# A change to a kernel

A Trainium2 kernel in raw Bass. Each change is traced through the code before it is run; then its result is given, and at the end why.

## The inputs

From the reference program:

~~~python
D_MODEL = 1024
BATCH = 1
SEQ = 128
DEPTH = 1
DEC_BATCH = 1
DEC_SEQ = 512
PAST_LEN = 128
GRID_W = 64
H_A = D_MODEL // 128
DK_A = 64
DV_A = 64
H_B = D_MODEL // 256
DQK_B = 64
DV_B = 128
A_QK = H_A * DK_A
A_V = H_A * DV_A
B_QK = H_B * 2 * DQK_B
B_V = H_B * DV_B
MIX_WIDTH = A_V + B_V
IN_SIZES = (A_QK, A_QK, A_V, A_V, 2 * H_A, 2 * H_A, B_QK, B_QK, B_V)
IN_COLS = 2 * A_QK + 2 * A_V + 4 * H_A + 2 * B_QK + B_V
CONV_K = 5
CHUNK = 64
Q_BLOCK = 128
D_FF = ((8 * D_MODEL // 3 + 127) // 128) * 128
N_MOD = 9
ROPE_THETA = 10000.0
ROPE_AXIS_DIM = DQK_B // 2
ROPE_PAIRS = ROPE_AXIS_DIM // 2
EPS = 1e-6
kernel_name = 'hybrid_deltanet_diffattn_prefix_dit_step'
~~~

The reference program's inputs, by name, type and shape:

~~~text
x_prompt: float32 [1, 128, 1024]
x_sample: float32 [1, 512, 1024]
cache_diff_k: float32 [1, 1, 128, 4, 2, 64]
cache_diff_v: float32 [1, 1, 128, 4, 128]
state_delta: float32 [1, 1, 2, 8, 64, 64]
c: float32 [1, 1024]
c_ctx: float32 [1024]
w_ada: float32 [1, 1024, 9216]
b_ada: float32 [1, 9216]
norm_ffn1: float32 [1, 1024]
w_ffn1_in: float32 [1, 1024, 5632]
w_ffn1_out: float32 [1, 2816, 1024]
norm_mix: float32 [1, 1024]
w_in: float32 [1, 1024, 3616]
conv_w: float32 [1, 5, 1536]
a_log: float32 [1, 2, 8]
dt_bias: float32 [1, 2, 8]
delta_norm: float32 [1, 64]
lambda_q1: float32 [1, 64]
lambda_k1: float32 [1, 64]
lambda_q2: float32 [1, 64]
lambda_k2: float32 [1, 64]
diff_norm: float32 [1, 128]
w_out: float32 [1, 1024, 1024]
norm_ffn2: float32 [1, 1024]
w_ffn2_in: float32 [1, 1024, 5632]
w_ffn2_out: float32 [1, 2816, 1024]
norm_final: float32 [1024]
~~~

## The kernel

This version passes the check below. Parts that the changes do not touch are left out, as marked.

~~~python
import math
from contextlib import ExitStack
import numpy as np
import concourse.bass as bass
from concourse import mybir
F32 = mybir.dt.float32
F32R = mybir.dt.float32r
ALU = mybir.AluOpType
ACT = mybir.ActivationFunctionType
AX = mybir.AxisListType
P = 128
D = 1024
KD = D // P
TC, TS = 128, 512
T = TC + TS
NT = T // P
HT = T // 2
DFF = 2816
NJ = DFF // P
HA, DK = 8, 64
HB = 4
NMOD = 9
CONV = 5
EPS = 1e-6
LAM_INIT = 0.8 - 0.6 * math.exp(-0.3 * 0)
LEVELS = [1, 2, 4, 8, 16, 32, 64]
COL_DEC = 2048
NDB = 4 * HA
COL_B = COL_DEC + NDB
SEGS = [(0, 0, 0, 0, TC), (1, 0, TC, TC, HT - TC), (1, 1, 0, HT, HT)]
ATT_UNITS = [(hb, 0, TC) for hb in range(HB)] + [(hb, q, P + TS) for hb in range(HB) for q in range(TC, T, P)]
NU = len(ATT_UNITS)
NORM_END = NU + 6
PE_T, DVE_T, ACT_T, POOL_T = 24, 23, 3, 10
MAKE_ORDER = [0, 1, 4, 2, 3]
MAKE_STAGES, MAKE_LAG = 26, 7
ROUNDS = [(2 * NT + 3 - c) // 4 for c in range(4)]
PE_C, DVE_C, POOL_C = 3, [6, 6, 5, 5], [2, 2, 3, 3]
ADA_MARKS = 14
def tile_of(step, d):
    return step if d == 0 else (0 if step == 0 else NT - step)
def norm_at(v):
    return divmod(v - 6, 4) if v >= 6 else (None, None)
def heads4_of(x, j):
    return x[:, :, 0:TC] if j == 0 else heads4(x[:, j - 1, TC:T], P)
def pick(x, j, *rest):
    if isinstance(j, int):
        return x[(slice(None), j) + rest]
    return x[(slice(None), bass.ds(j, 1)) + (rest or (slice(None),))].rearrange("p a b -> p (a b)")
def halves(x):
    return x.rearrange("p (a b) -> p a b", a=2)
def heads4(x, n):
    return x.rearrange("p (h n) -> p h n", n=n)
def spread(x, n):
    return x[:, :, None].broadcast_to([x.shape[0], x.shape[1], n])
N_IN, N_OUT = 2 * NJ, NJ
FFN_TILES = N_IN + N_OUT
TILE_FFN = [0, FFN_TILES + 28 + 8]
TILE_WIN = FFN_TILES
TILE_WBV = TILE_WIN + 24
TILE_WOUT = TILE_WIN + 28
PAIR = 2 * P
N_TILES = TILE_FFN[1] + FFN_TILES
CONST_NAMES = (["ident", "perm", "headones", "tri_f", "tri_b", "after", "before"] +
# ... lines 65 to 67 left out
    ident = np.eye(P)
# ... lines 69 to 73 left out
    after, before = (i[:, None] < i[None, :]) * 1.0, (i[:, None] > i[None, :]) * 1.0
    level, sides = [], []
    for b in LEVELS:
        half = (i // b) % 2
# ... lines 78 to 88 left out
N_SMALL = len(CONST_NAMES) * P
class Chain:
    def __init__(self, eng, sem):
        self.eng, self.sem, self.n, self.reg, self.m = eng, sem, 0, None, 0
    def link(self, ins):
        ins.then_inc(self.sem, 1)
        self.m += 1
        self.wait_back(0)
    def mark(self, ins):
        ins.then_inc(self.sem, 1)
        self.m += 1
    def wait_back(self, k):
        at = self.n + self.m - k
        self.eng.wait_ge(self.sem, at if self.reg is None else self.reg + at)
    def loop(self, i, per):
        self.n, self.m = self.n + self.m, 0
        self.reg, self.per = i * per, per
    def done(self, iters):
        assert self.m == self.per, (self.m, self.per)
        self.n, self.m, self.reg = self.n + iters * self.per, 0, None
def hybrid_step(nc, x_prompt, x_sample, cache_diff_k, cache_diff_v, state_delta, c, c_ctx, w_ada, b_ada,
# ... lines 110 to 113 left out
    with ctx:
        def sem(name):
            return ctx.enter_context(nc.semaphore(name))
        def holder(stack):
            return lambda name, shape, dt=F32: stack.enter_context(nc.sbuf_tensor(name, shape, dt))
# ... lines 119 to 132 left out
        ident = sb("ident", [P, P])
        ones_d = sb("ones_d", [P, P])
        cols_a = sb("cols_a", [P, 120])
        cols_b = sb("cols_b", [P, 62])
# ... lines 137 to 143 left out
        scratch = [sb(f"scratch{i}", [P, T]) for i in range(2)]
# ... lines 145 to 165 left out
        z_t = mb("z_t", [P, HB, T])
# ... lines 167 to 215 left out
        ps = ctx.enter_context(nc.psum_tensor("ps", [P, 8, 512], F32))
        def const(name):
            i = CONST_NAMES.index(name)
            return cst[:, i * P:(i + 1) * P]
        def over4(x):
            return x[:, None, :].broadcast_to([P, 4, P])
        def make_schedule():
            for at in range((2 * NT - 1) * MAKE_LAG + MAKE_STAGES):
                for u in range(2 * NT):
                    k = at - u * MAKE_LAG
                    if 0 <= k < MAKE_STAGES:
                        yield k, u % 4, u // 4, MAKE_ORDER[u // 2], u % 2
        w_landed = [sem(f"w_landed{i}") for i in range(2)]
        w_hi_ready, w_lo_ready, tile_done = sem("w_hi_ready"), sem("w_lo_ready"), sem("tile_done")
# ... lines 230 to 254 left out
            sem("att_" + n) for n in ("scores", "max", "exp", "weights", "turn", "turned", "pv", "out")]
        an_sq, an_mm, an_var, an_sd, an_rs, an_spread, an_tmp, an_hi, an_done = [
            sem("att_norm_" + n) for n in ("sq", "mm", "var", "sd", "rs", "spread", "tmp", "hi", "done")]
        kv_out, st_out, st_in, st_clear, y_out = sem("kv_out"), sem("st_out"), sem("st_in"), sem("st_clear"), sem("y_out")
        kv_turned, kv_copied = sem("kv_turned"), sem("kv_copied")
        t_pe, t_dve, t_act, t_pool = [[sem(f"make_t_{n}{c}") for c in range(4)] for n in ("pe", "dve", "act", "pool")]
        c_pe, c_dve, c_pool, c_act, o_added = [[sem(f"scan_{n}{b}") for b in range(4)]
                                               for n in ("pe", "dve", "pool", "act", "out")]
        o_pe, o_dve, o_act = sem("delta_out_pe"), sem("delta_out_dve"), sem("delta_out_act")
        o_normed, o_scaled, o_hi, o_lo = [sem("delta_out_" + n) for n in ("normed", "scaled", "hi", "lo")]
        y_scaled, y_turned = sem("y_scaled"), sem("y_turned")
        y_copied = [sem("y_copied_act"), sem("y_copied_dve")]
        block = ctx.enter_context(nc.Block())
        X_BASE = [0, 16]
        SEQ = [1, 3]
        ffn_w = [(w_ffn1_in, w_ffn1_out), (w_ffn2_in, w_ffn2_out)]
        win = w_in[0].rearrange("(k p) n -> p k n", p=P)
        def ada_load(eng, i, q, first=False):
            if not first:
                eng.wait_ge(ada_read, i * 2 + (q - 1))
            cols = slice(i * PAIR + 2 * KD * P, (i + 1) * PAIR + 2 * KD * P) if isinstance(i, int) else \
                bass.ds(i * PAIR + 2 * KD * P, PAIR)
            src = w_ada[0].rearrange("(k p) n -> p k n", p=P)[:, 4 * q:4 * q + 4, cols]
            eng.dma_start(ada_ffn[q][:].rearrange("p (k n) -> p k n", k=4), src).then_inc(ada_in[q], 16)
        @block.sync
        def _(sp):
            rows = [(0, b_ada[0].rearrange("(m p) -> m p", p=P)), (72, c.rearrange("a (m p) -> (a m) p", p=P)),
# ... lines 282 to 284 left out
                    (112, norm_final.rearrange("(m p) -> m p", p=P))]
            sp.dma_start(ident[:], consts[:, 0:P]).then_inc(small_in, 16)
            for at, src in rows:
                sp.dma_start(rows_a[at:at + src.shape[0], :], src).then_inc(small_in, 16)
# ... lines 289 to 295 left out
            for n in range(8):
# ... lines 297 to 300 left out
                sp.dma_start(ada_ring[n][:].rearrange("p (k n) -> p k n", k=KD),
                             ada_v[:, :, n * P:(n + 1) * P]).then_inc(ada_landed[n], 16)
            def w_load(n, s, src, first=False):
                if not first:
                    sp.wait_ge(w_lo_ready, n - 1)
                sp.dma_start(w_raw[s][:].rearrange("p (a b) -> p a b", a=src.shape[1]), src)\
                    .then_inc(w_landed[s], 16)
# ... lines 308 to 385 left out
        def _(act):
            own = Chain(act, act_own)
            def w_high(n, s, first=False):
                act.wait_ge(w_landed[s], n * 8 + (16 - 8 * s))
                if not first:
                    act.wait_ge(tile_done, n - 1)
                nc.scalar.copy(w_hi[s][:], w_raw[s][:]).then_inc(w_hi_ready, 1)
            def square_of(k, seq, after):
                if after is not None:
                    act.wait_ge(x_updated, after + k + 1)
                if seq * 8 + k >= 2:
                    act.wait_ge(sq_added, seq * 8 + k - 1)
                nc.scalar.activation(square[k % 2][:], x_t[:, k, :], ACT.Square).then_inc(sq_ready, 1)
            def norm(seq, spread=True):
                act.wait_ge(var_ready, seq + 1)
                nc.scalar.activation(tok_rs[:, 0:NT], tok_rs[:, 0:NT], ACT.Sqrt).then_inc(sd_ready, 1)
                if spread:
                    act.wait_ge(spread_mm, seq + 1)
                    nc.scalar.copy(halves(rstd[:]), ps[:, 2:4, 0:HT]).then_inc(rstd_ready, 1)
            def load_root_table():
                nc.scalar.activation(root_dummy[:], ident[:, 0:1], ACT.Sqrt)
            def modulate(nth):
                act.wait_ge(scales_ready, nth + 1)
                for k in range(KD):
                    act.wait_ge(hn_ready, nth * 8 + k + 1)
                    if k >= 2:
                        act.wait_ge(h_ready, nth * 8 + k - 1)
                    for grp, a, b in ((0, 0, TC), (1, TC, T)):
                        ins = nc.scalar.activation(square[k % 2][:, a:b], scratch[k % 2][:, a:b], ACT.Identity,
                                                   bias=mods[:, 24 * nth + k, grp:grp + 1],
                                                   scale=scales[:, nth, k, grp:grp + 1])
                    ins.then_inc(hf_ready, 1)
# ... lines 418 to 469 left out
            def to_conv(m, k):
                w_high(m + (TILE_WIN + 1), 1 - k)
                act.wait_ge(tile_done, m + (TILE_WIN + 1))
                for grp, half, col, tok, ln in SEGS:
                    a = 2 + tok + 2 * grp
                    ins = nc.scalar.copy(pick(pre, m, slice(a, a + ln)), ps[:, 2 * k + half, col:col + ln])
                ins.then_inc(proj_out, 1)
            def from_conv(m, k):
                act.wait_ge(conv_ready, m + 1)
                nc.scalar.activation(pick(pre, m, slice(0, TC)), conv_acc[k][:, 0:TC], ACT.Silu)
                nc.scalar.activation(pick(pre, m, slice(TC, T)), conv_acc[k][:, TC + 2:T + 2], ACT.Silu)\
                    .then_inc(conv_silu, 1)
# ... lines 482 to 543 left out
            def weights_out(v):
                nk = ATT_UNITS[v][2]
                act.wait_ge(s_turn, v + 1)
                if v >= 1:
                    act.wait_ge(s_pv, v)
                if nk == P:
                    nc.scalar.copy(att_wt[:, 0:P], ps[:, 4, 0:P]).then_inc(s_turned, 1)
                else:
                    nc.scalar.copy(att_wt[:, 0:512], ps[:, 4, :])
                    nc.scalar.copy(att_wt[:, 512:T], ps[:, 5, 0:P]).then_inc(s_turned, 1)
# ... lines 554 to 567 left out
            for v in range(NORM_END):
# ... lines 569 to 573 left out
                if k == 0:
                    act.wait_ge(s_out, 4 * j + 4)
                    nc.scalar.activation(heads4(square[0][:, 0:512], P), heads4_of(att_q, j), ACT.Square).then_inc(an_sq, 1)
                if k == 1:
                    act.wait_ge(an_var, j + 1)
                    nc.scalar.activation(tok_rs[:, 0:4], tok_rs[:, 0:4], ACT.Sqrt).then_inc(an_sd, 1)
                if k == 3:
                    act.wait_ge(an_tmp, j + 1)
                    nc.scalar.copy(heads4_of(h_hi[1], j), heads4(scratch[0][:, 0:512], P)).then_inc(an_hi, 1)
            act.wait_ge(an_done, 5)
            act.wait_ge(kv_out, 32)
            for i in range(2 * NT):
                act.wait_ge(kv_turned, i + 1)
                nc.scalar.copy((k_tok, v_tok)[i % 2][:, i // 2, :], ps[:, 4 + i % 4, :]).then_inc(kv_copied, 1)
            for k, c, r, t, g in make_schedule():
                if k == 0:
# ... lines 590 to 592 left out
                        for h in range(4):
                            q = 8 * d + 4 * g + h
                            ins = nc.scalar.activation(x[:, h, :], const(m), ACT.Copy, scale=beta[:, t, q:q + 1])
                        ins.then_inc(t_act[c], 1)
                if k == 3:
                    act.wait_ge(t_dve[c], r * DVE_T + 3)
                    nc.scalar.activation(x_w[c][:], x_w[c][:], ACT.Exp).then_inc(t_act[c], 1)
            for c in range(4):
                act.wait_ge(t_pe[c], ROUNDS[c] * PE_T)
            w_high(TILE_WOUT, 0)
            for s in range(NT):
                for b in range(4):
                    act.wait_ge(c_dve[b], s * DVE_C[b] + 1)
                    if s >= 1:
                        act.wait_ge(o_added[b], s)
                    for h in range(4):
                        q = 8 * (b // 2) + 4 * (b % 2) + h
                        ins = nc.scalar.activation(oq[b][:, h * DK:(h + 1) * DK], ps[:, 4 + b, 256 + h * DK:256 + (h + 1) * DK],
                                                   ACT.Copy, scale=egc[:, tile_of(s, b // 2), q:q + 1])
                    ins.then_inc(c_act[b], 1)
            for b in range(4):
                act.wait_ge(o_added[b], NT)
            for t in range(NT):
                nc.scalar.activation(sq_o[t], o_acc[:, t, :], ACT.Square).then_inc(o_act, 1)
            act.wait_ge(o_dve, 1)
            nc.scalar.activation(o_sum[:], o_sum[:], ACT.Sqrt).then_inc(o_act, 1)
            for t in range(NT):
                act.wait_ge(o_scaled, t + 1)
                nc.scalar.copy(h_hi[0][:, :, t * P:(t + 1) * P], heads4(scratch[t % 2][:, 0:512], P)).then_inc(o_hi, 1)
            load_root_table()
            for m in range(8):
                w_high(TILE_WOUT + m + 1, (m + 1) % 2)
                square_of(m, 2, 8)
            norm(2)
            modulate(2)
            act.wait_ge(st_out, 64)
            ffn(1)
            norm(3, spread=False)
            act.wait_ge(tokrs_ready, 4)
            for i in range(0, 2 * NT, 2):
                t, q = i % NT, i // NT
                act.wait_ge(y_turned, i + 1)
# ... lines 635 to 637 left out
        def _(dve):
            own = Chain(dve, dve_own)
            def w_low(n, s):
                dve.wait_ge(w_hi_ready, n + 1)
                nc.vector.tensor_tensor(w_lo[s][:], w_raw[s][:], w_hi[s][:].bitcast(F32), ALU.subtract)\
                    .then_inc(w_lo_ready, 1)
            def add_square(k, seq):
                dve.wait_ge(sq_ready, seq * 8 + k + 1)
                if k == 0:
                    if seq >= 1:
                        dve.wait_ge(mean_mm, seq)
                    nc.vector.tensor_copy(sumsq[:], square[0][:]).then_inc(sq_added, 1)
                else:
                    dve.wait_ge(sq_added, seq * 8 + k)
                    nc.vector.tensor_tensor(sumsq[:], sumsq[:], square[k % 2][:], ALU.add).then_inc(sq_added, 1)
            def norm(seq):
                dve.wait_ge(mean_mm, seq + 1)
                nc.vector.tensor_scalar(tok_rs[:, 0:NT], ps[:, 0, 0:NT], EPS, None, ALU.add).then_inc(var_ready, 1)
                dve.wait_ge(sd_ready, seq + 1)
                nc.vector.reciprocal(tok_rs[:, 0:NT], tok_rs[:, 0:NT]).then_inc(tokrs_ready, 1)
            def modulate(nth):
                if nth >= 1:
                    dve.wait_ge(mods_ready, NJ + nth)
                nc.vector.scalar_tensor_tensor(scales[:, nth], mods[:, 24 * nth + 8:24 * nth + 16, :], 1.0,
                                               spread(cols_a[:, 88 + 8 * nth:96 + 8 * nth], 2),
                                               op0=ALU.add, op1=ALU.mult).then_inc(scales_ready, 1)
                for k in range(KD):
                    dve.wait_ge(hf_ready, nth * 8 + k + 1)
                    hi, lo = h_hi[k // 4][:, k % 4, :], h_lo[k // 4][:, k % 4, :]
                    own.link(nc.vector.tensor_copy(hi, square[k % 2][:]))
                    nc.vector.tensor_tensor(lo, square[k % 2][:], hi.bitcast(F32), ALU.subtract).then_inc(h_ready, 1)
            def update_x(m, banks, gate):
                for grp, half, col, tok, ln in SEGS:
                    ins = nc.vector.scalar_tensor_tensor(x_t[:, m, tok:tok + ln], ps[:, banks + half, col:col + ln],
                                                         mods[:, gate * KD + m, grp:grp + 1], x_t[:, m, tok:tok + ln],
                                                         op0=ALU.mult, op1=ALU.add)
                ins.then_inc(x_updated, 1)
# ... lines 675 to 688 left out
            def ada_part(i, q, acc, ks=None):
                ks = ks or range(4 * q, 4 * q + 4)
                dve.wait_ge(ada_in[q], i * 16 + 16)
                if ks[0] == 4:
                    dve.wait_ge(ada_read, i * 2 + 1)
                ins = ada_terms(acc, ada_ffn[q], ks, 4 * q, 4 * q + 3)
                if ins is not None:
                    ins.then_inc(ada_read, 1)
            def mods_of(i, bank, n):
                m = i * 2 + 2 * KD
                at = slice(m, m + 2 * n) if isinstance(i, int) else bass.ds(m, 2 * n)
                nc.vector.tensor_tensor(mods[:, at, :], ps[:, bank, 400:400 + 4 * n].rearrange("p (m a) -> p m a", a=2),
                                        spread(cols_a[:, at], 2), ALU.add).then_inc(mods_ready, 1)
# ... lines 702 to 772 left out
            def ada_setup(i):
                dve.wait_ge(ada_wide_in[i], 16)
                ada_terms(ada_wide_acc[i], ada_wide[i], range(KD), 0, KD - 1).then_inc(ada_wide_read, 1)
# ... lines 776 to 813 left out
            def l2_mean(i):
                dve.wait_ge(l2_mm, i + 1)
                if i >= 2:
                    dve.wait_ge(l2_done, i - 1)
                nc.vector.tensor_scalar(halves(scratch[i % 2][:]), ps[:, 4:6, 0:HT], EPS, None, ALU.add).then_inc(l2_var, 1)
            def l2_scale(i):
                dve.wait_ge(l2_sd, i + 1)
                own.link(nc.vector.reciprocal(scratch[i % 2][:], scratch[i % 2][:]))
                nc.vector.scalar_tensor_tensor(pre[:, i, 0:T], pre[:, i, 0:T], DK ** -0.5 if i < 4 else 1.0,
                                               scratch[i % 2][:], op0=ALU.mult, op1=ALU.mult).then_inc(l2_done, 1)
            def rotate(r):
                dst = q_b[:, r % 4, TC:T] if r < 4 else k_all[:, r % 4, TC:T]
                dve.wait_ge(rot_mm, r + 1)
                own.link(nc.vector.tensor_tensor(rot_sin[r % 2][:, 0:TS], ps[:, 7, :], rope_sb[:, TS:2 * TS], ALU.mult))
                dve.wait_ge(rot_cos, r + 1)
                nc.vector.tensor_tensor(dst, rot_sin[r % 2][:, 0:TS], conv_acc[r % 2][:, 0:TS], ALU.add).then_inc(rot_done, 1)
# ... lines 830 to 872 left out
            def att_max(v, m):
                nk = ATT_UNITS[v][2]
                dve.wait_ge(s_mm, 2 * v + m + 1)
                src = ps[:, 2 * m, 0:P] if nk == P else ps[:, 2 * m:2 * m + 2, 0:HT]
                own.link(nc.vector.tensor_reduce(att_s[:, v % 2, 6 + m:7 + m], src, AX.X if nk == P else AX.XY, ALU.max))
                nc.vector.tensor_scalar(att_s[:, v % 2, m:m + 1], att_s[:, v % 2, 6 + m:7 + m], -DK ** -0.5, None,
                                        ALU.mult).then_inc(s_max, 1)
            def att_weights(v):
                nk, a = ATT_UNITS[v][2], att_s[:, v % 2, :]
                dve.wait_ge(s_exp, 2 * v + 2)
                own.link(nc.vector.reciprocal(a[:, 4:6], a[:, 2:4]))
                own.link(nc.vector.tensor_tensor(a[:, 5:6], a[:, 5:6], lam_t[:, 4:5], ALU.mult))
                own.link(nc.vector.tensor_scalar(att_v[:, 0:nk], att_p[v % 2][1][:, 0:nk], a[:, 5:6], None, ALU.mult))
                if v >= 2:
                    dve.wait_ge(s_turn, v - 1)
                nc.vector.scalar_tensor_tensor(att_w[v % 2][:, 0:nk], att_p[v % 2][0][:, 0:nk], a[:, 4:5], att_v[:, 0:nk],
                                               op0=ALU.mult, op1=ALU.subtract).then_inc(s_wts, 1)
            def att_out(v):
                hb, q0, nk = ATT_UNITS[v]
                dve.wait_ge(s_pv, v + 1)
                nc.vector.tensor_copy(att_q[:, hb, q0:q0 + P], ps[:, 6, 0:P]).then_inc(s_out, 1)
# ... lines 894 to 921 left out
            def where(s, b):
                d, g = b // 2, b % 2
                return d, g, tile_of(s, d), 8 * d + 4 * g
            for k, c, r, t, g in make_schedule():
# ... lines 926 to 950 left out
                if n >= 1 and part == 1:
                    dve.wait_ge(t_pe[c], pe0 + 9 + 3 * (n - 1))
                    dve.wait_ge(t_pool[c], r * POOL_T + 4 + n)
                    nc.vector.tensor_tensor(t_all[:, t, g, :], t_all[:, t, g, :], ps[:, bank, :],
                                            ALU.subtract).then_inc(t_dve[c], 1)
                if n >= 0 and part == 2 and n < 6:
                    dve.wait_ge(t_pe[c], pe0 + 7 + 3 * n)
                    nc.vector.tensor_tensor(t_cols[c][:], heads4(ps[:, bank, :], P), over4(const(f"sides{n + 1}")),
                                            ALU.mult).then_inc(t_dve[c], 1)
            def scan_a(s, b):
                d, g, t, q = where(s, b)
                dve.wait_ge(c_pe[b], s * PE_C + 1)
                nc.vector.tensor_tensor(heads4(r_s[b][:], DK), heads4(ps[:, 4 + b, 0:256], DK),
                                        spread(egc[:, t, q:q + 4], DK), ALU.mult).then_inc(c_dve[b], 1)
                dve.wait_ge(c_dve[b], s * DVE_C[b] + 1)
                nc.vector.tensor_tensor(r_s[b][:], v_tok[:, t, g * 256:g * 256 + 256], r_s[b][:],
                                        ALU.subtract).then_inc(c_dve[b], 1)
            def one_p(s, b):
                d, g, t, q = where(s, b)
                if s == 0:
                    for c in range(2):
                        dve.wait_ge(t_pe[c], ROUNDS[c] * PE_T)
                nc.vector.tensor_tensor(p_one[b][:], heads4(p_all[:, t, g, :], P), over4(const(("tri_f", "tri_b")[d])),
                                        ALU.mult).then_inc(c_dve[b], 1)
            def scan_b(s, b):
                d, g, t, q = where(s, b)
                dve.wait_ge(c_pe[b], s * PE_C + 2)
                nc.vector.tensor_tensor(heads4(u_s[b][:], DK), heads4(ps[:, 4 + b, 0:256], DK),
                                        spread(beta[:, t, q:q + 4], DK), ALU.mult).then_inc(c_dve[b], 1)
            def scan_c(s, b):
                d, g, t, q = where(s, b)
                S = st[0 if s == 0 else 1]
                if s == 1:
                    dve.wait_ge(st_in, 64)
                dve.wait_ge(c_pe[b], s * PE_C + 3)
                for h in range(4):
                    cc, e = h // 2, h % 2
                    rows, cols = slice(e * DK, e * DK + DK), slice(e * DK, e * DK + DK)
                    ins = nc.vector.scalar_tensor_tensor(
                        S[rows, d, 2 * g + cc, cols], S[rows, d, 2 * g + cc, cols], gl[rows, t, q + h:q + h + 1],
                        ps[rows, 4 + b, cc * P + e * DK:cc * P + e * DK + DK], op0=ALU.mult, op1=ALU.add)
                ins.then_inc(c_dve[b], 1)
                nc.vector.tensor_tensor(oq[b], oq[b], ps[:, 4 + b, 256:512], ALU.add).then_inc(c_dve[b], 1)
            for s in range(NT):
                for stage, slots in ((scan_a, 4), (one_p, 2), (scan_b, 4), (scan_c, 4)):
                    for b in range(slots):
                        stage(s, b)
            w_low(TILE_WOUT, 0)
            for t in range(NT):
                dve.wait_ge(o_act, t + 1)
                own.link(nc.vector.tensor_reduce(o_sum[:, t, :], heads4(sq_o[t], DK), AX.X, ALU.add))
            nc.vector.tensor_scalar(o_sum[:], o_sum[:], 1.0 / DK, EPS, ALU.mult, ALU.add).then_inc(o_dve, 1)
            dve.wait_ge(o_act, NT + 1)
            own.link(nc.vector.reciprocal(o_sum[:], o_sum[:]))
            for t in range(NT):
                nc.vector.tensor_tensor(heads4(o_acc[:, t, :], DK), heads4(o_acc[:, t, :], DK),
                                        spread(o_sum[:, t, :], DK), ALU.mult).then_inc(o_normed, 1)
            def o_gate(t):
                dve.wait_ge(o_pe, t + 1)
                if t >= 2:
                    dve.wait_ge(o_lo, t - 1)
                nc.vector.scalar_tensor_tensor(heads4(scratch[t % 2][:, 0:512], P), heads4(ps[:, t % 4, :], P),
                                               cols_b[:, 60:61], z_t[:, :, t * P:(t + 1) * P],
                                               op0=ALU.mult, op1=ALU.mult).then_inc(o_scaled, 1)
            o_gate(0)
            for t in range(NT):
                if t + 1 < NT:
                    o_gate(t + 1)
                dve.wait_ge(o_hi, t + 1)
                nc.vector.tensor_tensor(h_lo[0][:, :, t * P:(t + 1) * P], heads4(scratch[t % 2][:, 0:512], P),
                                        h_hi[0][:, :, t * P:(t + 1) * P].bitcast(F32), ALU.subtract).then_inc(o_lo, 1)
            for m in range(8):
                w_low(TILE_WOUT + m + 1, (m + 1) % 2)
                dve.wait_ge(tile_done, TILE_WOUT + m + 1)
                update_x(m, 2 * (m % 2), 5)
                add_square(m, 2)
            norm(2)
            modulate(2)
            ffn(1)
            norm(3)
            dve.wait_ge(tokrs_ready, 4)
            for i in range(1, 2 * NT, 2):
# ... lines 1033 to 1037 left out
        def _(pool):
            own = Chain(pool, pool_own)
            def scale_x(nth, seq):
                pool.wait_ge(rstd_ready, seq + 1)
                for k in range(KD):
                    if k >= 2:
                        pool.wait_ge(hf_ready, nth * 8 + k - 1)
                    nc.gpsimd.tensor_tensor(scratch[k % 2][:], x_t[:, k, :], rstd[:], ALU.mult).then_inc(hn_ready, 1)
            scale_x(0, 0)
            scale_x(1, 1)
            pool.wait_ge(tile_done, FFN_TILES)
            for a in (0, TC + 2, T + 4):
                nc.gpsimd.memset(pre[:, :, a:a + 2], 0.0).then_inc(pads_set, 1)
            nc.gpsimd.memset(ones_1[:], 1.0).then_inc(pads_set, 1)
            pool.wait_ge(mix_in, 16 * 11)
            pool.wait_ge(conv_silu, 12)
            for r in range(8):
                pool.wait_ge(proj_out, 17 + r)
                src = q_b[:, r % 4, TC:T] if r < 4 else k_b[:, r % 4, TC:T]
                if r >= 2:
                    pool.wait_ge(rot_done, r - 1)
                nc.gpsimd.tensor_tensor(conv_acc[r % 2][:, 0:TS], src, rope_sb[:, 0:TS], ALU.mult).then_inc(rot_cos, 1)
            pool.wait_ge(an_done, 5)
            pool.wait_ge(kv_out, 32)
            nc.gpsimd.memset(st[0][:], 0.0).then_inc(st_clear, 1)
            nc.gpsimd.memset(st[1][:], 0.0).then_inc(st_clear, 1)
            pool.wait_ge(kv_copied, 2 * NT)
            nc.gpsimd.memset(o_acc, 0.0).then_inc(st_clear, 1)
            for k, c, r, t, g in make_schedule():
                tt, dve0, pool0 = heads4(t_all[:, t, g, :], P), r * DVE_T, r * POOL_T
                if k == 2:
                    pool.wait_ge(t_act[c], r * ACT_T + 2)
                    nc.gpsimd.tensor_tensor(tt_cols[c][:], tt_cols[c][:], m_t[c][:], ALU.add).then_inc(t_pool[c], 1)
                if k == 4:
                    pool.wait_ge(t_act[c], r * ACT_T + 3)
                    pool.wait_ge(t_pool[c], pool0 + 1)
                    nc.gpsimd.tensor_tensor(tt_cols[c][:], tt_cols[c][:], x_w[c][:], ALU.mult).then_inc(t_pool[c], 1)
                if k == 6:
                    pool.wait_ge(t_dve[c], dve0 + 4)
                    nc.gpsimd.tensor_tensor(tt, m_t[c][:], over4(const("level0")), ALU.mult).then_inc(t_pool[c], 1)
                if k == 7:
                    pool.wait_ge(t_pool[c], pool0 + 3)
                    nc.gpsimd.tensor_tensor(tt, over4(const("ident")), tt, ALU.subtract).then_inc(t_pool[c], 1)
                if k >= 8 and k % 3 == 2 and k < 24:
                    n = (k - 5) // 3
                    if n == 1:
                        pool.wait_ge(t_pool[c], pool0 + 4)
                    else:
                        pool.wait_ge(t_dve[c], dve0 + 8 + 3 * (n - 2))
                    nc.gpsimd.tensor_tensor(tt_cols[c][:], tt, over4(const(f"sides{n}")), ALU.mult).then_inc(t_pool[c], 1)
            for c in range(4):
                pool.wait_ge(t_dve[c], ROUNDS[c] * DVE_T)
            def add_out(s, b):
                t, g = tile_of(s, b // 2), b % 2
                pool.wait_ge(c_dve[b], (s + 1) * DVE_C[b])
                out = o_acc[:, t, g * 256:g * 256 + 256]
                if b >= 2 and s == 0:
                    pool.wait_ge(o_added[b - 2], 1)
                elif b >= 2 or s >= 3:
                    pool.wait_ge(o_added[(b + 2) % 4], min(s, NT - s))
                nc.gpsimd.tensor_tensor(out, out, oq[b], ALU.add).then_inc(o_added[b], 1)
            pool.wait_ge(st_clear, 3)
            for s in range(NT):
                for b in range(4):
                    t, g = tile_of(s, b // 2), b % 2
                    if s >= 1:
                        pool.wait_ge(c_pe[b], (s - 1) * PE_C + 2)
                    nc.gpsimd.tensor_tensor(t_one[b][:], heads4(t_all[:, t, g, :], P), over4(const(("tri_f", "tri_b")[b // 2])),
                                            ALU.mult).then_inc(c_pool[b], 1)
                for b in range(4):
# ... lines 1108 to 1110 left out
                    if s >= 1:
                        pool.wait_ge(c_pe[b], s * PE_C)
                    nc.gpsimd.tensor_tensor(heads4(kg[b], DK), heads4(k_tok[:, t, g * 256:g * 256 + 256], DK),
                                            spread(ekg[:, t, 8 * d + 4 * g:8 * d + 4 * g + 4], DK), ALU.mult)\
# ... lines 1115 to 1120 left out
            scale_x(2, 2)
        @block.tensor
        def _(pe):
            def product(out, k0, weights, x_parts, start, stop):
                hi, lo = weights
                xh, xl = x_parts
                nc.tensor.matmul(out, lo, xh, start=start, stop=False)
                nc.tensor.matmul(out, hi, xl, start=False, stop=False)
                return nc.tensor.matmul(out, hi, xh, start=False, stop=stop)
            def dense(s, banks, per_k=None):
                for k in range(KD):
                    if per_k is not None:
                        pe.wait_ge(h_ready, per_k + k + 1)
                    w = (w_hi[s][:, k * P:(k + 1) * P], w_lo[s][:, k * P:(k + 1) * P])
                    for half in range(2):
                        x = [h[k // 4][:, k % 4, half * HT:half * HT + HT] for h in (h_hi, h_lo)]
                        ins = product(ps[:, banks + half, 0:HT], k, w, x, k == 0, k == KD - 1)
                return ins
            def mean(seq):
                pe.wait_ge(sq_added, 8 * (seq + 1))
                for t in range(NT):
                    ins = nc.tensor.matmul(ps[:, 0, t:t + 1], sumsq[:, t * P:(t + 1) * P], ones_d[:, 0:1], start=True, stop=True)
                ins.then_inc(mean_mm, 1)
            def spread_rs(seq):
                pe.wait_ge(tokrs_ready, seq + 1)
                for t in range(NT):
                    for a, b in ((t * P, min(t * P + P, HT)), (max(t * P, HT), t * P + P)):
                        if a < b:
                            bank, at = 2 + a // HT, a % HT
                            ins = nc.tensor.matmul(ps[:, bank, at:at + b - a], tok_rs[:, t:t + 1].broadcast_to([P, P]),
                                                   ident[:, a - t * P:b - t * P], start=True, stop=True)
                ins.then_inc(spread_mm, 1)
            def ada(tile, out):
                for a in range(KD):
                    ins = nc.tensor.matmul(out, tile[:, a * P:(a + 1) * P], cond[:, a, :], start=(a == 0), stop=(a == KD - 1))
                ins.then_inc(ada_used, 1)
            def ada_sum(bank, at, acc):
                for u in range(2):
                    for g in range(2):
                        c = at + 2 * u + g
                        ins = nc.tensor.matmul(ps[:, bank, c:c + 1], acc[:, g * PAIR + u * P:g * PAIR + (u + 1) * P],
                                               ones_col[:], start=True, stop=True)
                ins.then_inc(ada_summed, 1)
            def ffn(f):
                base, J = TILE_FFN[f], NJ * f
                def hidden(j, par, first):
                    pe.wait_ge(w_lo_ready, j * 2 + (base + 1))
                    if not first:
                        pe.wait_ge(silu_ready, j + (J - 1))
                    dense(0, 4 * par, 16 * f if first and par == 0 else None).then_inc(tile_done, 1)
                    pe.wait_ge(w_lo_ready, j * 2 + (base + 2))
                    if not first:
                        pe.wait_ge(act_ready, j + (J - 1))
                    if f == 0 and (par == 1 or not first):
                        pe.wait_ge(ada_read, j * 2)
                        ada_sum(4 * par + 2, 400, ada_acc)
                    dense(1, 4 * par + 2).then_inc(tile_done, 1)
                def down(n, s, j, mm_wait, start, stop, hf, before_last=None):
                    pe.wait_ge(w_lo_ready, n + 1)
# ... lines 1180 to 1211 left out
                    def last_pair():
                        pe.wait_ge(ada_read, 2 * NJ)
                        ada_sum(6, 400, ada_acc)
# ... lines 1215 to 1256 left out
            def values(q):
                s = q % 2
                for kk in range(2):
                    k = 2 * q + kk
                    w = [x[s][:, kk * 512:kk * 512 + 512] for x in (w_hi, w_lo)]
                    for t in range(NT):
                        hh, hl = [h[k // 4][:, k % 4, t * P:(t + 1) * P] for h in (h_hi, h_lo)]
                        out = ps[:, t, :]
                        nc.tensor.matmul(out, hl, w[0], start=(k == 0), stop=False)
                        nc.tensor.matmul(out, hh, w[1], start=False, stop=False)
                        ins = nc.tensor.matmul(out, hh, w[0], start=False, stop=(k == KD - 1))
                ins.then_inc(tile_done, 1)
            def gates():
                pe.wait_ge(gate_split, 2)
                for half in range(2):
                    for k in range(KD):
                        x = [h[k // 4][:, k % 4, half * HT:half * HT + HT] for h in (h_hi, h_lo)]
                        w = [g[:, k * NDB:(k + 1) * NDB] for g in (gate_hi, gate_lo)]
                        ins = product(ps[0:NDB, 4 + half, 0:HT], k, w, x, k == 0, k == KD - 1)
                ins.then_inc(gate_mm, 1)
            def gates_turn():
                pe.wait_ge(gate_copied, 1)
                for t in range(NT):
                    ins = nc.tensor.transpose(ps[:, 6, t * NDB:(t + 1) * NDB], gate_fm[:, t * P:(t + 1) * P],
                                              ident[0:NDB, 0:NDB])
                ins.then_inc(gate_mm, 1)
            def decays():
                pe.wait_ge(sc_dve, 3)
                pe.wait_ge(pads_set, 4)
                for lhs, at, cols in ((const("tri_f"), 0, slice(0, 8)), (const("tri_b"), 40, slice(8, 16)),
                                      (ones_1[:], 80, slice(0, 16))):
                    n = NT * (cols.stop - cols.start)
                    ins = nc.tensor.matmul(ps[:, 6, at:at + n].rearrange("p (t n) -> p t n", t=NT), lhs, g_t[:, :, cols],
                                           start=True, stop=True)
                ins.then_inc(sc_pe, 1)
# ... lines 1292 to 1346 left out
            def turn(v):
                nk = ATT_UNITS[v][2]
                pe.wait_ge(s_wts, v + 1)
                if v >= 1:
                    pe.wait_ge(s_turned, v)
                for kt in range(nk // P):
                    ins = nc.tensor.transpose(ps[:, 4 + kt // 4, (kt % 4) * P:(kt % 4 + 1) * P], att_w[v % 2][:, kt * P:(kt + 1) * P],
                                              ident[:])
                ins.then_inc(s_turn, 1)
            def weigh(v):
                hb, q0, nk = ATT_UNITS[v]
                pe.wait_ge(s_turned, v + 1)
                if v >= 1:
                    pe.wait_ge(s_out, v)
                for kt in range(nk // P):
                    vals = cv_tok[:, hb * P:(hb + 1) * P] if nk > P and kt == 0 else v_b[:, kt, hb * P:(hb + 1) * P]
                    ins = nc.tensor.matmul(ps[:, 6, 0:P], vals, att_wt[:, kt * P:(kt + 1) * P],
                                           start=(kt == 0), stop=(kt == nk // P - 1))
                ins.then_inc(s_pv, 1)
# ... lines 1366 to 1402 left out
            def qk(t, g, h, which):
                rows = slice((h % 2) * DK, (h % 2) * DK + DK)
                return pre[rows, which + 2 * g + h // 2, t * P:(t + 1) * P]
            def products(t, g, c, bank, which, e):
                for h in (e, e + 2):
                    ins = nc.tensor.matmul(ps[:, bank, h * P:(h + 1) * P], qk(t, g, h, 4), qk(t, g, h, which),
                                           start=True, stop=True)
                ins.then_inc(t_pe[c], 1)
            def four(c, op):
                for h in range(4):
                    ins = op(ps[:, 2 * c, h * P:(h + 1) * P], h)
                ins.then_inc(t_pe[c], 1)
# ... lines 1415 to 1452 left out
            def scan_a(s, b):
# ... lines 1454 to 1459 left out
                else:
                    pe.wait_ge(c_dve[b], s * DVE_C[b])
                if s == 1:
                    pe.wait_ge(st_in, 64)
# ... lines 1464 to 1469 left out
            def scan_b(s, b):
                pe.wait_ge(c_dve[b], s * DVE_C[b] + 2)
                pe.wait_ge(c_act[b], s + 1)
                pe.wait_ge(c_pool[b], s * POOL_C[b] + 1)
                for h in range(4):
                    ins = nc.tensor.matmul(ps[:, 4 + b, h * DK:(h + 1) * DK], t_one[b][:, h, :],
                                           r_s[b][:, h * DK:(h + 1) * DK], start=True, stop=True)
                ins.then_inc(c_pe[b], 1)
            def scan_c(s, b):
                pe.wait_ge(c_dve[b], (s + 1) * DVE_C[b] - 2)
                pe.wait_ge(c_pool[b], (s + 1) * POOL_C[b])
                for cc in range(2):
                    nc.tensor.matmul(ps[:, 4 + b, cc * P:(cc + 1) * P], kg[b][:, cc * P:(cc + 1) * P],
                                     u_s[b][:, cc * P:(cc + 1) * P], start=True, stop=True)
                for h in range(4):
                    ins = nc.tensor.matmul(ps[:, 4 + b, 256 + h * DK:256 + (h + 1) * DK], p_one[b][:, h, :],
                                           u_s[b][:, h * DK:(h + 1) * DK], start=True, stop=True)
                ins.then_inc(c_pe[b], 1)
            for s in range(NT):
                for stage in (scan_a, scan_b, scan_c):
                    for b in range(4):
                        stage(s, b)
            for t in range(NT):
                pe.wait_ge(o_normed, t + 1)
                if t >= 4:
                    pe.wait_ge(o_scaled, t - 3)
                for a in range(4):
                    ins = nc.tensor.transpose(ps[:, t % 4, a * P:(a + 1) * P], o_acc[:, t, a * P:(a + 1) * P], ident[:])
                ins.then_inc(o_pe, 1)
            pe.wait_ge(o_lo, NT)
            for m in range(2):
                pe.wait_ge(w_lo_ready, TILE_WOUT + m + 1)
                dense(m, 2 * m).then_inc(tile_done, 1)
            with pe.Fori(0, 3) as i:
                for k in range(2):
                    pe.wait_ge(w_lo_ready, i * 2 + (TILE_WOUT + 3 + k))
                    pe.wait_ge(x_updated, i * 2 + (8 + 1 + k))
                    dense(k, 2 * k).then_inc(tile_done, 1)
            mean(2)
            spread_rs(2)
            ffn(1)
            pe.wait_ge(x_updated, X_BASE[1] + 8)
# ... lines 1512 to 1522 left out
_INS = ['x_prompt', 'x_sample', 'cache_diff_k', 'cache_diff_v', 'state_delta', 'c', 'c_ctx', 'w_ada', 'b_ada',
# ... lines 1524 to 1526 left out
_OUTS = [(1, TC, D), (1, TS, D), (TC, HB * P), (TC, HB * P), (2, HA, DK, DK)]
def kernel(**inputs):
# ... lines 1529 to 1533 left out
    for name in _INS + ["consts", "rope"]:
        a = np.ascontiguousarray(tables[name] if name in tables else inputs[name])
        arrays[f"in_{name}"] = a
        args.append(nc.dram_tensor(f"in_{name}", a.shape, F32, kind="ExternalInput").ap())
    for i, shape in enumerate(_OUTS):
        args.append(nc.dram_tensor(f"out_{i}", shape, F32, kind="ExternalOutput").ap())
# ... lines 1540 to 1545 left out
~~~

## The check

Each version is built for the chip and then run in the instruction-level simulator with its race detector on. The run must end, and the outputs must be finite and agree with the reference within bounds. A version can fail by a data race, a semaphore race, a deadlock, NaN or inf, wrong values, a read of memory that it has not written, or a refusal by the build. The simulator fills memory that was never written with NaN and refuses most reads of bytes that still belong to an earlier tile. The race detector takes semaphore waits and drains, with what follows from them, as order. Queue order serves between TensorE's matmuls and transposes, except in the row-tile case below; on another engine it does not order a compute instruction's write after an earlier compute instruction's read, whatever the distance. It also counts as data races, when nothing orders them, two engines on one PSUM bank and 32-partition quadrant, reads included; two matmuls from different row tiles of one tiling mode into one bank and quadrant; and two Pool instructions in which different Q7 cores both read or both write the same 16 partitions, the cores being counted from each operand's start partition. A wait on an engine's compute instruction covers its earlier compute instructions. Most reads of SBUF or PSUM bytes last written under another tensor's name are refused, padding included.

## Change 1, to the kernel above

~~~diff
--- before.py
+++ after.py
@@ -33,6 +33,8 @@
 NORM_END = NU + 6
 PE_T, DVE_T, ACT_T, POOL_T = 24, 23, 3, 10
 MAKE_ORDER = [0, 1, 4, 2, 3]
+OUT_ORDER = [0, 2, 3, 1, 4]
+OUT_EARLY = 3
 MAKE_STAGES, MAKE_LAG = 26, 7
 ROUNDS = [(2 * NT + 3 - c) // 4 for c in range(4)]
 PE_C, DVE_C, POOL_C = 3, [6, 6, 5, 5], [2, 2, 3, 3]
@@ -261,6 +263,7 @@
         c_pe, c_dve, c_pool, c_act, o_added = [[sem(f"scan_{n}{b}") for b in range(4)]
                                                for n in ("pe", "dve", "pool", "act", "out")]
         o_pe, o_dve, o_act = sem("delta_out_pe"), sem("delta_out_dve"), sem("delta_out_act")
+        o_sd = sem("delta_out_sd")
         o_normed, o_scaled, o_hi, o_lo = [sem("delta_out_" + n) for n in ("normed", "scaled", "hi", "lo")]
         y_scaled, y_turned = sem("y_scaled"), sem("y_turned")
         y_copied = [sem("y_copied_act"), sem("y_copied_dve")]
@@ -599,7 +602,8 @@
                     nc.scalar.activation(x_w[c][:], x_w[c][:], ACT.Exp).then_inc(t_act[c], 1)
             for c in range(4):
                 act.wait_ge(t_pe[c], ROUNDS[c] * PE_T)
-            w_high(TILE_WOUT, 0)
+            for m in range(2):
+                w_high(TILE_WOUT + m, m)
             for s in range(NT):
                 for b in range(4):
                     act.wait_ge(c_dve[b], s * DVE_C[b] + 1)
@@ -610,18 +614,26 @@
                         ins = nc.scalar.activation(oq[b][:, h * DK:(h + 1) * DK], ps[:, 4 + b, 256 + h * DK:256 + (h + 1) * DK],
                                                    ACT.Copy, scale=egc[:, tile_of(s, b // 2), q:q + 1])
                     ins.then_inc(c_act[b], 1)
-            for b in range(4):
-                act.wait_ge(o_added[b], NT)
-            for t in range(NT):
+            load_root_table()
+            for p, t in enumerate(OUT_ORDER):
+                if p in (0, OUT_EARLY):
+                    for b in range(4):
+                        act.wait_ge(o_added[b], NT - 1 if p == 0 else NT)
                 nc.scalar.activation(sq_o[t], o_acc[:, t, :], ACT.Square).then_inc(o_act, 1)
-            act.wait_ge(o_dve, 1)
-            nc.scalar.activation(o_sum[:], o_sum[:], ACT.Sqrt).then_inc(o_act, 1)
-            for t in range(NT):
-                act.wait_ge(o_scaled, t + 1)
-                nc.scalar.copy(h_hi[0][:, :, t * P:(t + 1) * P], heads4(scratch[t % 2][:, 0:512], P)).then_inc(o_hi, 1)
+                if p in (OUT_EARLY - 1, NT - 1):
+                    for i in range(0 if p < OUT_EARLY else OUT_EARLY, p + 1):
+                        act.wait_ge(o_dve, i + 1)
+                        x = o_sum[:, OUT_ORDER[i], :]
+                        nc.scalar.activation(x, x, ACT.Sqrt).then_inc(o_sd, 1)
+            for p, t in enumerate(OUT_ORDER):
+                act.wait_ge(o_scaled, p + 1)
+                nc.scalar.copy(h_hi[0][:, :, t * P:(t + 1) * P], heads4(scratch[p % 2][:, 0:512], P)).then_inc(o_hi, 1)
             load_root_table()
             for m in range(8):
                 w_high(TILE_WOUT + m + 1, (m + 1) % 2)
+            for m in range(8):
+                if m >= 1:
+                    w_high(TILE_WOUT + m + 1, (m + 1) % 2)
                 square_of(m, 2, 8)
             norm(2)
             modulate(2)
@@ -991,36 +1003,56 @@
                         ps[rows, 4 + b, cc * P + e * DK:cc * P + e * DK + DK], op0=ALU.mult, op1=ALU.add)
                 ins.then_inc(c_dve[b], 1)
                 nc.vector.tensor_tensor(oq[b], oq[b], ps[:, 4 + b, 256:512], ALU.add).then_inc(c_dve[b], 1)
+            def o_mean(p):
+                x = o_sum[:, OUT_ORDER[p], :]
+                dve.wait_ge(o_act, p + 1)
+                own.link(nc.vector.tensor_reduce(x, heads4(sq_o[OUT_ORDER[p]], DK), AX.X, ALU.add))
+                nc.vector.tensor_scalar(x, x, 1.0 / DK, EPS, ALU.mult, ALU.add).then_inc(o_dve, 1)
+            def o_norm(p):
+                t = OUT_ORDER[p]
+                x = o_sum[:, t, :]
+                dve.wait_ge(o_sd, p + 1)
+                own.link(nc.vector.reciprocal(x, x))
+                nc.vector.tensor_tensor(heads4(o_acc[:, t, :], DK), heads4(o_acc[:, t, :], DK), spread(x, DK),
+                                        ALU.mult).then_inc(o_normed, 1)
+            def o_gate(p):
+                t = OUT_ORDER[p]
+                dve.wait_ge(o_pe, p + 1)
+                if p >= 2:
+                    dve.wait_ge(o_lo, p - 1)
+                nc.vector.scalar_tensor_tensor(heads4(scratch[p % 2][:, 0:512], P), heads4(ps[:, 4 + p % 4, :], P),
+                                               cols_b[:, 60:61], z_t[:, :, t * P:(t + 1) * P],
+                                               op0=ALU.mult, op1=ALU.mult).then_inc(o_scaled, 1)
+            def o_low(p):
+                t = OUT_ORDER[p]
+                dve.wait_ge(o_hi, p + 1)
+                nc.vector.tensor_tensor(h_lo[0][:, :, t * P:(t + 1) * P], heads4(scratch[p % 2][:, 0:512], P),
+                                        h_hi[0][:, :, t * P:(t + 1) * P].bitcast(F32), ALU.subtract).then_inc(o_lo, 1)
             for s in range(NT):
+                if s == 1:
+                    for m in range(2):
+                        w_low(TILE_WOUT + m, m)
                 for stage, slots in ((scan_a, 4), (one_p, 2), (scan_b, 4), (scan_c, 4)):
+                    if s == NT - 1 and stage is scan_c:
+                        for p in range(OUT_EARLY):
+                            o_mean(p)
                     for b in range(slots):
                         stage(s, b)
-            w_low(TILE_WOUT, 0)
-            for t in range(NT):
-                dve.wait_ge(o_act, t + 1)
-                own.link(nc.vector.tensor_reduce(o_sum[:, t, :], heads4(sq_o[t], DK), AX.X, ALU.add))
-            nc.vector.tensor_scalar(o_sum[:], o_sum[:], 1.0 / DK, EPS, ALU.mult, ALU.add).then_inc(o_dve, 1)
-            dve.wait_ge(o_act, NT + 1)
-            own.link(nc.vector.reciprocal(o_sum[:], o_sum[:]))
-            for t in range(NT):
-                nc.vector.tensor_tensor(heads4(o_acc[:, t, :], DK), heads4(o_acc[:, t, :], DK),
-                                        spread(o_sum[:, t, :], DK), ALU.mult).then_inc(o_normed, 1)
-            def o_gate(t):
-                dve.wait_ge(o_pe, t + 1)
-                if t >= 2:
-                    dve.wait_ge(o_lo, t - 1)
-                nc.vector.scalar_tensor_tensor(heads4(scratch[t % 2][:, 0:512], P), heads4(ps[:, t % 4, :], P),
-                                               cols_b[:, 60:61], z_t[:, :, t * P:(t + 1) * P],
-                                               op0=ALU.mult, op1=ALU.mult).then_inc(o_scaled, 1)
+            for p in range(OUT_EARLY):
+                o_norm(p)
+            for p in range(OUT_EARLY, NT):
+                o_mean(p)
             o_gate(0)
-            for t in range(NT):
-                if t + 1 < NT:
-                    o_gate(t + 1)
-                dve.wait_ge(o_hi, t + 1)
-                nc.vector.tensor_tensor(h_lo[0][:, :, t * P:(t + 1) * P], heads4(scratch[t % 2][:, 0:512], P),
-                                        h_hi[0][:, :, t * P:(t + 1) * P].bitcast(F32), ALU.subtract).then_inc(o_lo, 1)
+            o_gate(1)
+            for p in range(OUT_EARLY, NT):
+                o_norm(p)
+            for p in range(NT):
+                o_low(p)
+                if p + 2 < NT:
+                    o_gate(p + 2)
             for m in range(8):
-                w_low(TILE_WOUT + m + 1, (m + 1) % 2)
+                if m >= 1:
+                    w_low(TILE_WOUT + m + 1, (m + 1) % 2)
                 dve.wait_ge(tile_done, TILE_WOUT + m + 1)
                 update_x(m, 2 * (m % 2), 5)
                 add_square(m, 2)
@@ -1093,8 +1125,8 @@
                 out = o_acc[:, t, g * 256:g * 256 + 256]
                 if b >= 2 and s == 0:
                     pool.wait_ge(o_added[b - 2], 1)
-                elif b >= 2 or s >= 3:
-                    pool.wait_ge(o_added[(b + 2) % 4], min(s, NT - s))
+                elif s > NT - s:
+                    pool.wait_ge(o_added[(b + 2) % 4], NT - s + 1)
                 nc.gpsimd.tensor_tensor(out, out, oq[b], ALU.add).then_inc(o_added[b], 1)
             pool.wait_ge(st_clear, 3)
             for s in range(NT):
@@ -1127,14 +1159,14 @@
                 nc.tensor.matmul(out, lo, xh, start=start, stop=False)
                 nc.tensor.matmul(out, hi, xl, start=False, stop=False)
                 return nc.tensor.matmul(out, hi, xh, start=False, stop=stop)
-            def dense(s, banks, per_k=None):
-                for k in range(KD):
+            def dense(s, banks, per_k=None, ks=range(KD), first=0, last=KD - 1):
+                for k in ks:
                     if per_k is not None:
                         pe.wait_ge(h_ready, per_k + k + 1)
                     w = (w_hi[s][:, k * P:(k + 1) * P], w_lo[s][:, k * P:(k + 1) * P])
                     for half in range(2):
                         x = [h[k // 4][:, k % 4, half * HT:half * HT + HT] for h in (h_hi, h_lo)]
-                        ins = product(ps[:, banks + half, 0:HT], k, w, x, k == 0, k == KD - 1)
+                        ins = product(ps[:, banks + half, 0:HT], k, w, x, k == first, k == last)
                 return ins
             def mean(seq):
                 pe.wait_ge(sq_added, 8 * (seq + 1))
@@ -1489,17 +1521,27 @@
                 for stage in (scan_a, scan_b, scan_c):
                     for b in range(4):
                         stage(s, b)
-            for t in range(NT):
-                pe.wait_ge(o_normed, t + 1)
-                if t >= 4:
-                    pe.wait_ge(o_scaled, t - 3)
+            def turn_out(p):
+                t = OUT_ORDER[p]
+                pe.wait_ge(o_normed, p + 1)
+                if p < 4:
+                    pe.wait_ge(c_dve[p], NT * DVE_C[p])
+                else:
+                    pe.wait_ge(o_scaled, p - 3)
                 for a in range(4):
-                    ins = nc.tensor.transpose(ps[:, t % 4, a * P:(a + 1) * P], o_acc[:, t, a * P:(a + 1) * P], ident[:])
+                    ins = nc.tensor.transpose(ps[:, 4 + p % 4, a * P:(a + 1) * P], o_acc[:, t, a * P:(a + 1) * P], ident[:])
                 ins.then_inc(o_pe, 1)
+            for p in range(OUT_EARLY):
+                turn_out(p)
+            for m in range(2):
+                pe.wait_ge(w_lo_ready, TILE_WOUT + m + 1)
+                dense(m, 2 * m, ks=range(4, KD), first=4, last=None)
+                if m == 0:
+                    for p in range(OUT_EARLY, NT):
+                        turn_out(p)
             pe.wait_ge(o_lo, NT)
             for m in range(2):
-                pe.wait_ge(w_lo_ready, TILE_WOUT + m + 1)
-                dense(m, 2 * m).then_inc(tile_done, 1)
+                dense(m, 2 * m, ks=range(4), first=None, last=3).then_inc(tile_done, 1)
             with pe.Fori(0, 3) as i:
                 for k in range(2):
                     pe.wait_ge(w_lo_ready, i * 2 + (TILE_WOUT + 3 + k))
~~~

### Trace

1. The hunks, in order.
   - Constants: `OUT_ORDER = [0, 2, 3, 1, 4]`, `OUT_EARLY = 3`.
   - New semaphore `o_sd`.
   - ACT: `w_high(TILE_WOUT + m, m)` for m = 0, 1 before the scan (w_hi[0], w_hi[1]).
   - ACT tail: earlier root table load; squares in OUT_ORDER; per-tile Sqrt with `o_sd`; copies to h_hi[0] by p. The old loop over `w_high` stays, and a second loop over m is added.
   - DVE: `o_mean`, `o_norm`, `o_gate`, `o_low`; two `w_low` at s == 1; the m = 0 `w_low` guarded away.
   - Pool: `add_out` cross waits changed.
   - PE: `dense` takes ks, first, last; `turn_out` uses banks 4..7; dense(0) and dense(1) are split into k 4..7, then k 0..3.

2. Early o_acc reads. Are tiles 0, 2, 3 final when ACT squares them at `o_added[b] >= 4`? With NT = 5, forward step s adds tile s, and backward steps 0..4 add tiles 0, 4, 3, 2, 1. Step 4 adds only tiles 4 and 1. Four adds per slot therefore cover tiles 0, 2, 3, and positions 3 and 4 wait for 5. Closed.

3. `add_out`. At s = 3, forward adds tile 3, which backward added at its step 2, so a count of 3 is needed; `NT - s + 1` gives 3. Backward at s = 3 adds tile 2, which forward added at step 2: 3 again. At s = 4 the other side's step was 1, a count of 2, and the formula gives 2. At s = 1, 2 neither side meets an earlier add of the other. The s = 0 case keeps its own wait. These waits are right.

4. Does the early mean block the scan? DVE stops before scan_c of s = 4 for `o_act` 1..3. ACT by then needs only scan_a's c_dve count at s = 4 and `o_added` 4, which rest on step 3. PE scan_b(4) depends on c_act, which precedes the squares in ACT's order. No cycle appears in the printed lines. ACT's Sqrt for i = 0..2 waits `o_dve` 1..3, posted by those same o_mean calls. For i = 3, 4 ACT has issued both squares first, and DVE reaches o_mean(3), o_mean(4) without needing o_sd 4.

5. Hazards on o_sum and o_acc. Reduce to tensor_scalar has `own.link`; tensor_scalar to Sqrt has o_dve; Sqrt to reciprocal has o_sd; reciprocal to multiply has a link. The multiply overwrites o_acc after ACT's square, through `o_act`, o_dve and o_sd. All closed.

6. PSUM. turn_out(p), p < 4, writes bank 4 + p after `c_dve[p] >= NT * DVE_C[p]`, the last DVE read of that bank. turn_out(4) rewrites bank 4 after `o_scaled >= 1`, the gate read of position 0. dense(0) uses banks 0, 1 and dense(1) banks 2, 3. Each half has its own bank, with start at k == 4 only and stop at k == 3, so the later k 0..3 accumulate. The PSUM page of the Trainium skill says a first_mm clears bits only in its own bank and written quadrants, so the transposes in other banks do no harm. The upper k read h_hi[1] and h_lo[1], which the lower tail does not write.

7. Gates. o_gate(0) and o_gate(1) need o_pe 1, 2, from turn_out(0..2). o_gate(2) comes after o_low(0) and waits o_lo 1, freeing scratch[0]. o_norm(3), o_norm(4) precede the o_pe 4, 5 waits. PE reaches turn_out(3) after the upper half of dense(0), whose w_lo_ready was posted at s == 1. It flows.

8. The doubled ACT loop, now:
   `for m in range(8): w_high(TILE_WOUT + m + 1, (m + 1) % 2)`
   then `for m in range(8): if m >= 1: w_high(...)`, `square_of(m, 2, 8)`.
   Write W for TILE_WOUT. The pre-scan loop already did W and W+1. The first trip of the first loop is w_high(W+1, 1) again: it waits w_landed[1] for tile W+1 and `tile_done >= W`, both met long before, and rewrites w_hi[1].

9. Who reads w_hi[1] around it? PE's `dense(1, 2, ks=range(4, KD), ...)` is issued after turn_out(4), and dense(1) with ks 0..3 after o_lo 5. ACT reaches the rewrite after `o_scaled >= 5`, which follows o_pe 5, that is turn_out(4). That covers PE's work up to turn_out(4) only; dense(1) upper comes after it. ACT has no wait on tile_done W+2, and PE has no wait on the extra w_hi_ready. dense(1) lower waits `o_lo >= 5`, which rests on o_hi 5, an ACT instruction before the rewrite. So the write of w_hi[1] is unordered with PE reads on both sides, on every schedule. This is a data race even though the bytes might be the same.

10. w_raw[1] as well. `w_load(W+3, 1)` waits only `w_lo_ready >= W+2`, reached at s == 1 of the scan. The repeated copy reads w_raw[1], and its wait accepts tile W+1's landing, so the DMA of W+3 can run beside it. If it has landed, w_hi[1] takes tile W+3's weights before dense(1) lower. The SP call site is left out, but the printed body of `w_load` has no other wait.

11. Following the loop further. w_high(W+2, 0) waits tile_done W+1 and w_high(W+3, 1) waits W+2; PE can post both. w_high(W+4, 0) needs the load of W+4, which waits `w_lo_ready >= W+3`. That is DVE's w_low(W+2, 0) at m = 1. DVE at m = 0 runs update_x, then add_square(0, 2), which waits `sq_ready >= 17`, posted by square_of(0, 2, 8), after ACT's whole first loop. ACT waits for SP, SP for DVE, DVE for ACT. PE also stops at w_lo_ready W+3. This is a certain deadlock, later in time than step 9.

12. Other moves. The early w_low(W+1, 1) writes w_lo[1] after the old tile's reads, since w_high(W+1) waited `tile_done >= W`. Whether w_lo or sq_o shares bytes with scan buffers lies in lines left out.

13. Weighing. Two faults come from the retained loop. The unordered rewrite of w_hi[1] against dense(1), with the w_raw[1] read against the next load, is met first and needs no particular timing. The hang at w_high(W+4, 0) follows it and would be the report only if the detector has not spoken. The forecast is a data race, with deadlock as the alternative.

Verdict before the run: it fails with a data race (chance of passing: 2 in 100).

### Result

The version failed with a data race.

~~~text
RaceCondition: Single-core race (core 0)
READ(w_raw1) without proper synchronization with prior op WRITE(w_raw1) that updates w_landed1 to 784, but this READ only waited on w_landed1 >= 768. The prior op is SDMA packets on HWDGE queue of SP (qSPDynamicHW) engines 0,1,2,3,4,5,6,7,8,9,10,11,12,13,14,15 (#157 on engine 0).
Prior Instruction I-301 :  SP DMACopy out=[dt.float32@w_raw1_set:[[1024, 128], [128, 8], [1, 128]], R64[SP_bcreg0_lo:SP_bcreg0_hi]] in=[dt.float32@in_w_out_set:R[SP_tmp_299][[1024, 128], [131072, 8], [1, 128]], R64[SP_bcreg0_lo:SP_bcreg0_hi]] queue=qSPDynamicHW mode=Copy oob_is_err=True cce_op=AluOpType.bypass single_packet=False ant_dge_precooked=True  update:S[w_landed1]+=16
Current Instruction I-1520 : ACT TensorCopy wait:S[tile_done]>=94 out=[dt.float32r@w_hi1_set:[[1024, 128], [1, 1024]]] in=[dt.float32@w_raw1_set:[[1024, 128], [1, 1024]]]  update:S[w_hi_ready]++1
~~~

## Trying a fix

Steps 8 and 10 found it: I-1520 is the repeated w_high(95, 1), with TILE_WOUT = 94. Its wait, w_landed1 >= 768, counts tile 95; I-301 brings tile 97, count 784. The retained ACT loop must go, leaving one copy per tile. The DVE loop is already guarded.

~~~diff
--- before.py
+++ after.py
@@ -630,6 +630,4 @@
                 nc.scalar.copy(h_hi[0][:, :, t * P:(t + 1) * P], heads4(scratch[p % 2][:, 0:512], P)).then_inc(o_hi, 1)
             load_root_table()
-            for m in range(8):
-                w_high(TILE_WOUT + m + 1, (m + 1) % 2)
             for m in range(8):
                 if m >= 1:
~~~

ACT then copies tiles 94 and 95 before the scan and 96 to 102 in the guarded loop, matching the DVE sequence. Tile 97's load follows w_low(95, 1), and square_of(0, 2, 8) no longer sits behind eight copies, so the cycle of step 11 goes too. The remaining risk is an alias in left-out lines, of sq_o or w_lo with scan buffers, now used earlier. The printed waits look complete, so a pass is likelier. Chance of passing: 82 in 100.

The patched version passed the check.

The pass confirms that one copy per tile is enough in the simulator and that the run now ends, so the cycle of step 11 is gone as well; the patched version was not run on a chip. The patch cures the fault and gives up no part of the change: both early `w_high` calls and the split `dense` stay. The forecast's doubt about `sq_o` and `w_lo` was a guess at left-out lines, and the check raised nothing there.

## Why change 1 failed

The rule, from the check and the message, is that a DMA's write and an engine's read of the same bytes must be ordered one way or the other, by semaphore waits or drains and what follows from them: here, the read waits for the full count that the write posts, or the write is held until the read is done. A count that an earlier load reached gives no order against a later load. Before the change each tile was copied once, and `w_low` of that tile stood between the copy and the next load into the same raw buffer. The pre-scan copy of tile 95 keeps that protection, so only the repeat lacked it.

A chip would be harmed, by the code (not run): the copy may put tile 97 or a mixture into `w_hi[1]` while `dense(1, ...)` still needs tile 95, and the cycle of step 11 would then hang it.

The trace in hindsight. The forecast was right. Step 10 decided it: a wait that "accepts tile W+1's landing" beside the load of W+3 is the reported pair. Step 9 found a second race of the same repeated copy, on `w_hi[1]` against PE; step 13 led with it, and the message names the `w_raw1` pair. The hang of step 11 recounts correctly but was not reached. The patched version has neither second fault, since both came from the deleted loop. Step 12 left possible sharing of bytes to left-out lines; the pass settles that doubt in the simulator only. Step 10 noted that the SP call site is left out, and I-301 confirms the load.

To carry over. When a change moves or splits a loop of buffer refills, list every call with its tile number and check that each tile is copied exactly once, or that the next load and the readers of the copy are ordered against the repeat. A repeated copy carries an old threshold that no longer protects the raw buffer once the next load has been released.
